# A change to a kernel

A Trainium2 kernel in Tile. Each change is traced through the code before it is run; then its result is given, and at the end why.

## The reference

~~~python
import jax, jax.numpy as jnp
from jax import lax
import numpy as np
D_MODEL = 1024
BATCH = 1
SEQ = 1024
DEPTH = 1
PLE_DIM = 256
HG_HEADS = 4
HG_DK = 128
HG_DV = 128
HG_KW = HG_HEADS * HG_DK
HG_VW = HG_HEADS * HG_DV
HG_CHUNK = 64
FOX_HEADS = 8
FOX_DH = 64
FOX_W = FOX_HEADS * FOX_DH
FOX_BLOCK = 128
D_FF = ((-(-8 * D_MODEL // 3) + 255) // 256) * 256
EPS = 1e-6
OFF_HG_Q = 0
OFF_HG_F = OFF_HG_Q + HG_KW
OFF_HG_I = OFF_HG_F + HG_KW
OFF_HG_G = OFF_HG_I + HG_VW
OFF_FOX_Q = OFF_HG_G + HG_VW
OFF_FOX_K = OFF_FOX_Q + FOX_W
OFF_FOX_V = OFF_FOX_K + FOX_W
OFF_FOX_F = OFF_FOX_V + FOX_W
OFF_GATE = OFF_FOX_F + FOX_HEADS
IN_COLS = OFF_GATE + 2 * D_MODEL
kernel_name = "hgrn2_fox_gated_hybrid"
def rms_norm(x, g):
    xf = x.astype(jnp.float32)
    y = xf * lax.rsqrt(jnp.mean(xf * xf, axis=-1, keepdims=True) + EPS)
    return (y * g.astype(jnp.float32)).astype(x.dtype)
def hgrn2_mixer(q, f_logit, i, g, lb, o_gain):
    B, S, _ = q.shape
    f32 = jnp.float32
    qf = jax.nn.silu(q.astype(f32))
    fg = lb + (1.0 - lb) * jax.nn.sigmoid(f_logit.astype(f32))
    kf = 1.0 - fg
    logf = jnp.log(fg)
    vf = i.astype(f32)
    n = S // HG_CHUNK
    def to_chunks(t, d):
        return t.reshape(B, n, HG_CHUNK, HG_HEADS, d).transpose(1, 0, 3, 2, 4)
    qc = to_chunks(qf, HG_DK)
    kc = to_chunks(kf, HG_DK)
    vc = to_chunks(vf, HG_DV)
    bc = jnp.cumsum(to_chunks(logf, HG_DK), axis=3)
    causal = jnp.tril(jnp.ones((HG_CHUNK, HG_CHUNK), dtype=bool))[:, :, None]
    def step(state, xs):
        qt, kt, vt, bt = xs
        inter = jnp.einsum('bhtc,bhcv->bhtv', qt * jnp.exp(bt), state)
        diff = bt[:, :, :, None, :] - bt[:, :, None, :, :]
        decay = jnp.exp(jnp.where(causal, diff, -jnp.inf))
        scores = jnp.einsum('bhtc,bhsc,bhtsc->bhts', qt, kt, decay)
        intra = jnp.einsum('bhts,bhsv->bhtv', scores, vt)
        b_last = bt[:, :, -1:, :]
        new_state = (jnp.exp(b_last[:, :, 0, :])[..., None] * state
                     + jnp.einsum('bhsc,bhsv->bhcv', kt * jnp.exp(b_last - bt), vt))
        return new_state, inter + intra
    s0 = jnp.zeros((B, HG_HEADS, HG_DK, HG_DV), f32)
    _, o = lax.scan(step, s0, (qc, kc, vc, bc))
    o = o.transpose(1, 0, 3, 2, 4).reshape(B, S, HG_HEADS, HG_DV)
    o = rms_norm(o, o_gain).reshape(B, S, HG_VW)
    o = o * jax.nn.silu(g.astype(f32))
    return o.astype(q.dtype)
def forgetting_attention(q, k, v, f_logit, f_bias, q_gain, k_gain):
    B, S, _ = q.shape
    f32 = jnp.float32
    def heads(t):
        return t.reshape(B, S, FOX_HEADS, FOX_DH).transpose(0, 2, 1, 3)
    qh = rms_norm(heads(q), q_gain).astype(f32)
    kh = rms_norm(heads(k), k_gain).astype(f32)
    vh = heads(v)
    logf = jax.nn.log_sigmoid(f_logit.astype(f32) + f_bias.astype(f32))
    c = jnp.cumsum(logf, axis=1).transpose(0, 2, 1)
    scale = FOX_DH ** -0.5
    outs = []
    for blk in range(S // FOX_BLOCK):
        t0 = blk * FOX_BLOCK
        t1 = t0 + FOX_BLOCK
        s = jnp.einsum('bhtd,bhsd->bhts', qh[:, :, t0:t1], kh[:, :, :t1]) * scale
        s = s + c[:, :, t0:t1, None] - c[:, :, None, :t1]
        mask = (t0 + jnp.arange(FOX_BLOCK))[:, None] >= jnp.arange(t1)[None, :]
        s = jnp.where(mask, s, -jnp.inf)
        pr = jax.nn.softmax(s, axis=-1).astype(vh.dtype)
        outs.append(jnp.einsum('bhts,bhsd->bhtd', pr, vh[:, :, :t1]))
    o = jnp.concatenate(outs, axis=2)
    return o.transpose(0, 2, 1, 3).reshape(B, S, FOX_W)
def setup_inputs(seed: int = 0) -> dict:
    key = jax.random.key(seed)
    ks = jax.random.split(key, 24)
    f32 = jnp.float32
    def w(k, shape, fan_in):
        return jax.random.normal(k, shape, f32) * (fan_in ** -0.5)
    def gain(k, shape):
        return 1.0 + 0.02 * jax.random.normal(k, shape, f32)
    return {
        "x": jax.random.normal(ks[0], (BATCH, SEQ, D_MODEL), f32),
        "p": jax.random.normal(ks[1], (DEPTH, BATCH, SEQ, PLE_DIM), f32),
        "norm_mix_g": gain(ks[2], (DEPTH, D_MODEL)),
        "w_in": w(ks[3], (DEPTH, D_MODEL, IN_COLS), D_MODEL),
        "hg_lb_logits": 0.1 * jax.random.normal(ks[4], (DEPTH + 1, HG_KW), f32),
        "hg_onorm_g": gain(ks[5], (DEPTH, HG_DV)),
        "fox_f_bias": jax.random.uniform(ks[6], (DEPTH, FOX_HEADS), f32, minval=1.0, maxval=4.0),
        "fox_q_norm_g": gain(ks[7], (DEPTH, FOX_DH)),
        "fox_k_norm_g": gain(ks[8], (DEPTH, FOX_DH)),
        "w_branch_a": w(ks[9], (DEPTH, HG_VW, D_MODEL), HG_VW),
        "w_branch_b": w(ks[10], (DEPTH, FOX_W, D_MODEL), FOX_W),
        "w_out": w(ks[11], (DEPTH, D_MODEL, D_MODEL), D_MODEL),
        "norm_ffn_g": gain(ks[12], (DEPTH, D_MODEL)),
        "w_ffn_gate": w(ks[13], (DEPTH, D_MODEL, D_FF), D_MODEL),
        "w_ffn_up": w(ks[14], (DEPTH, D_MODEL, D_FF), D_MODEL),
        "w_ffn_down": w(ks[15], (DEPTH, D_FF, D_MODEL), D_FF),
        "norm_ple_g": gain(ks[16], (DEPTH, D_MODEL)),
        "w_ple_gate": w(ks[17], (DEPTH, D_MODEL, D_MODEL), D_MODEL),
        "w_ple_proj": w(ks[18], (DEPTH, PLE_DIM, D_MODEL), PLE_DIM),
    }
def reference(x, p, norm_mix_g, w_in, hg_lb_logits, hg_onorm_g, fox_f_bias, fox_q_norm_g,
              fox_k_norm_g, w_branch_a, w_branch_b, w_out, norm_ffn_g, w_ffn_gate, w_ffn_up,
              w_ffn_down, norm_ple_g, w_ple_gate, w_ple_proj):
    lower_bounds = jnp.cumsum(jax.nn.softmax(hg_lb_logits.astype(jnp.float32), axis=0), axis=0)
    for layer in range(DEPTH):
        h = rms_norm(x, norm_mix_g[layer])
        z = h @ w_in[layer]
        y_a = hgrn2_mixer(z[..., OFF_HG_Q:OFF_HG_F], z[..., OFF_HG_F:OFF_HG_I],
                          z[..., OFF_HG_I:OFF_HG_G], z[..., OFF_HG_G:OFF_FOX_Q],
                          lower_bounds[layer], hg_onorm_g[layer])
        y_b = forgetting_attention(z[..., OFF_FOX_Q:OFF_FOX_K], z[..., OFF_FOX_K:OFF_FOX_V],
                                   z[..., OFF_FOX_V:OFF_FOX_F], z[..., OFF_FOX_F:OFF_GATE],
                                   fox_f_bias[layer], fox_q_norm_g[layer], fox_k_norm_g[layer])
        gate_a = jax.nn.sigmoid(z[..., OFF_GATE:OFF_GATE + D_MODEL])
        gate_b = jax.nn.sigmoid(z[..., OFF_GATE + D_MODEL:IN_COLS])
        merged = gate_a * (y_a @ w_branch_a[layer]) + gate_b * (y_b @ w_branch_b[layer])
        x = x + merged @ w_out[layer]
        hf = rms_norm(x, norm_ffn_g[layer])
        x = x + (jax.nn.silu(hf @ w_ffn_gate[layer]) * (hf @ w_ffn_up[layer])) @ w_ffn_down[layer]
        hp = rms_norm(x, norm_ple_g[layer])
        x = x + jax.nn.sigmoid(hp @ w_ple_gate[layer]) * (p[layer] @ w_ple_proj[layer])
    return x
_drawn_inputs = setup_inputs
def setup_inputs(seed=0):
    import zlib
    import numpy as np
    out = dict(_drawn_inputs(seed))
    spreads = {}
    factors = {'norm_mix_g': 5.052,
     'hg_lb_logits': 8.0,
     'hg_onorm_g': 7.57,
     'fox_q_norm_g': 8.0,
     'fox_k_norm_g': 8.0,
     'norm_ffn_g': 14.751,
     'norm_ple_g': 200.0,
     'w_ple_gate': 22.848,
     'p': 8.0,
     'w_ple_proj': 8.0}
    for name, (base, spread) in spreads.items():
        noise = np.random.default_rng([zlib.crc32(name.encode()), seed]).standard_normal(out[name].shape)
        drawn = base * np.exp(spread * noise) if base else spread * noise
        out[name] = __import__('jax').numpy.asarray(drawn.astype(out[name].dtype))
    for name, factor in factors.items():
        out[name] = (out[name] * factor).astype(out[name].dtype)
    return out
~~~

## The kernel

This version passes the check below. Parts that the changes do not touch are left out, as marked.

~~~python
import math
from contextlib import ExitStack
import numpy as np
import concourse.bass as bass
import concourse.tile as tile
from concourse import mybir
F32 = mybir.dt.float32
R = mybir.dt.float32r
U8 = mybir.dt.uint8
BF = mybir.dt.bfloat16
AF = mybir.ActivationFunctionType
ALU = mybir.AluOpType
AX = mybir.AxisListType
PSUM = bass.MemoryType.PSUM
DRAM = bass.MemoryType.DRAM
P = 128
T = 1024
D = 1024
KT = D // P
HALF = 512
D_FF = 2816
NFF = D_FF // P
NPAIR = NFF // 2
HG_HEADS = 4
PAIRS = 4
EPS = 1e-6
NEG = -1.0e30
WIDE = 17 * 64
PAD = 72
LEVELS = (64, 32, 16, 8, 4, 2, 1)
BIG = 2.0 ** 64
TINY = 2.0 ** -40
U_IN = 0
N_IN = 44
U_BR = U_IN + N_IN
U_OUT = U_BR + 8
U_GATE = U_OUT + 8
U_UP = U_GATE + NFF
U_DOWN = U_UP + NFF
U_PG = U_DOWN + NFF
U_PP = U_PG + 8
N_UNITS = U_PP + 2
C_ID, C_ONE, C_BLK, C_NH, C_SM = 0, 128, 129, 131, 163
S_MIX, S_FFN, S_PLE, S_LB, S_ON, S_GQ, S_GK, S_FB = 0, 8, 16, 24, 32, 33, 34, 35
N_SM = 43
GATES_BEFORE = ((7, 2), (18, 2), (22, 2))
NS = 6 + 2 + 3 + 1
NZ = 3
NW = 6
N_CONST = C_SM + N_SM
M_NAT, M_DIAG, M_TR, N_MASK = 896, 1024, 1280, 1408
def layer(ctx, tc, xT, pT, wts, wf_in, consts, masks, outT):
    nc = tc.nc
    dma = nc.sync.dma_start
    act = nc.scalar.activation
    tt = nc.vector.tensor_tensor
    stt = nc.vector.scalar_tensor_tensor
    ptt = nc.gpsimd.tensor_tensor
    pts = nc.gpsimd.tensor_scalar
    mm = nc.tensor.matmul
    const = ctx.enter_context(tc.tile_pool(name="const", bufs=1))
    const.tile([P, PAD], F32, name="pad")
    edge = ctx.enter_context(tc.tile_pool(name="edge", bufs=1, side="right"))
    edge.tile([P, 120], F32, name="edge")
    xpool = ctx.enter_context(tc.tile_pool(name="xpool", bufs=32))
    wpool = ctx.enter_context(tc.tile_pool(name="wpool", bufs=3))
    psum = ctx.enter_context(tc.tile_pool(name="psum", bufs=2, space=PSUM))
    dram = ctx.enter_context(tc.tile_pool(name="dram", bufs=1, space=DRAM))
    def bank(tag, bufs):
        return psum.tile([P, HALF], F32, tag=tag, bufs=bufs, name=f"ps_{tag}")
# ... lines 71 to 73 left out
    cf = const.tile([P, N_CONST], F32, name="cf")
# ... lines 75 to 81 left out
    def wide(tag, dt, bufs=None):
        return wpool.tile([P, WIDE], dt, tag=tag, bufs=bufs, name=tag)
    def fetch(u):
        if u not in raws:
            t = wide("raw", F32, 2)
            raws[u] = t[:, 0:D]
            if u in (16, 17):
                raws[u] = t[:, 0:4 * 264]
                v = raws[u].rearrange("p (k c) -> p k c", c=264)
                dma(v[:, :, 0:256], wts[u].rearrange("p (k c) -> p k c", c=256))
                dma(v[:, :, 256:264],
                    wf_in.rearrange("p (k c) -> p k c", c=8)[:, (u - 16) * 4:(u - 15) * 4])
            else:
                dma(raws[u], wts[u])
    def prep(u, pool=None, tag="w", bufs=None):
        if u in splits:
            return
        fetch(u)
        raw = raws.pop(u)
        if pool is None:
            hi, lo = [wide(t, R)[:, 0:raw.shape[1]] for t in ("whi", "wlo")]
        else:
            hi, lo = [pool.tile([P, D], R, tag=tag + t, name=t, bufs=bufs) for t in ("hi", "lo")]
        nc.scalar.copy(hi, raw)
        tt(lo, raw, hi.bitcast(F32), ALU.subtract)
        splits[u] = (hi, lo)
# ... lines 108 to 121 left out
    def weight(u, ahead=2):
        for i in range(pos[u], min(pos[u] + ahead + 1, len(order))):
            if (order[i] < U_GATE) == (u < U_GATE):
                prep(order[i])
        return splits.pop(u)
    def mm3(ps, w, x, k, first, last, more=False):
        mm(ps, w[0], x[0], start=first, stop=False, skip_group_check=more)
        mm(ps, w[0], x[1], start=False, stop=False, skip_group_check=more)
        mm(ps, w[1], x[0], start=False, stop=last, skip_group_check=more)
    def project(u, xs, banks):
        hi, lo = weight(u)
        for h in range(2):
            n = len(xs[h])
            for k in range(n):
                s = slice(k * P, (k + 1) * P)
                mm3(banks[h], (hi[:, s], lo[:, s]), xs[h][k], k, k == 0, k == n - 1)
    def split_scaled(src, gain, h):
        hi = xpool.tile([P, HALF], R, tag="x", name="xhi")
        lo = xpool.tile([P, HALF], R, tag="x", name="xlo")
        act(hi, src, AF.Copy if gain is None else AF.Identity,
            scale=1.0 if gain is None else gain)
        if gain is None:
            tt(lo, src, hi.bitcast(F32), ALU.subtract)
        else:
            stt(lo, src, gain, hi.bitcast(F32), ALU.mult, ALU.subtract)
        return hi, lo
    def broadcast_rows(r8, h, ps):
        for q in range(4):
            c = h * 4 + q
            nc.tensor.transpose(ps[:, q * P:(q + 1) * P],
                                r8[:, c:c + 1].broadcast_to([P, P]), ident)
    def rms_stats(acc, bank, tag="r8"):
        ps = bank()
        for b in range(8):
            mm(ps[:, b:b + 1], acc[:, b * P:(b + 1) * P], ones1, start=True, stop=True)
        nat = const.tile([P, 8], F32, tag="nat", name="nat")
        r8 = const.tile([P, 8], F32, tag=tag, name="r8")
        nc.vector.tensor_scalar(nat, ps[:, 0:8], 1.0 / D, EPS, ALU.mult, ALU.add)
        ptt(r8, nat, neghalf[:, 0:8], ALU.pow)
        return r8
    def rms_spread(r8, bank):
        rb = const.tile([P, T], F32, tag="rb", name="rb")
        for h in range(2):
            pr = bank()
            broadcast_rows(r8, h, pr)
            nc.scalar.copy(rb[:, h * HALF:(h + 1) * HALF], pr)
        return rb
    hv = lambda t, h: t[:, h * HALF:(h + 1) * HALF]
# ... lines 170 to 172 left out
    zpool = zstack.enter_context(tc.tile_pool(name="zpool", bufs=3, side="right"))
    dma(cf, consts)
    hstack = ExitStack()
    hg = hstack.enter_context(tc.tile_pool(name="hg", bufs=2, side="right"))
    page = lambda tag, bufs=None: hg.tile([P, T], F32, tag=tag, bufs=bufs, name=tag)
    w2 = lambda: hg.tile([P, HALF], F32, tag="w2", bufs=NW, name="w2")
    cm = hg.tile([P, 12 * P], U8, tag="cm", bufs=1, name="cm")
    def halves(t):
        return [hv(t, 0), hv(t, 1)]
    def skew(t, off, *dims):
        return bass.AP(t.tensor, t.offset + off, [list(t.ap[0])] + [list(d) for d in dims])
    hT = [[], []]
    hR = []
    acc = const.tile([P, T], F32, tag="rb", name="acc")
    def v_banks():
        return [zbank() for _ in range(3)] + [mbank() for _ in range(3)] + [abank() for _ in range(2)]
    def v_products(u, kk, k, banks, odd):
        hi, lo = splits[u]
        w = slice(kk * HALF, (kk + 1) * HALF)
# ... lines 192 to 202 left out
    raw = wide("raw", F32, 2)[:, 0:D]
    w0 = [wide(t, R)[:, 0:D] for t in ("whi", "wlo")]
    splits[order[0]] = w0
    for k in range(KT):
        xr = zpool.tile([P, T], F32, tag="z", name="xr") if k % 6 < 3 else page("w4", 3)
# ... lines 208 to 235 left out
    for c in range(8):
        t = w2() if c < 4 else hg.tile([P, HALF], F32, tag=("Kt", "Qt")[c % 2], name="vraw")
        (nc.scalar.copy if c % 2 else nc.vector.tensor_copy)(t, vb[c])
        vraw.append(t)
    mfa = zpool.tile([P, T], F32, tag="z", name="mfa")
    dma(mfa, masks[:, 0:T])
    mfb = zpool.tile([P, T], F32, tag="z", name="mfb")
# ... lines 243 to 245 left out
    identb = const.tile([P, P], BF, name="identb")
    nc.vector.tensor_copy(identb, ident)
    mnat = const.tile([P, P], BF, name="mnat")
    nc.vector.tensor_copy(mnat, mfa[:, M_NAT:M_NAT + P])
    mtr = const.tile([P, P], BF, name="mtr")
    nc.vector.tensor_copy(mtr, mfb[:, M_TR - T:M_TR - T + P])
    lb = const.tile([P, 4], F32, name="lb")
    oml = const.tile([P, 4], F32, name="oml")
    le = const.tile([P, 8], F32, name="le")
    lm = const.tile([P, 4], F32, name="lm")
# ... lines 256 to 264 left out
    gq8 = const.tile([P, 1], F32, name="gq8")
    nc.vector.tensor_scalar(gq8, sm[:, S_GQ:S_GQ + 1], 0.125, None, ALU.mult)
    def zproj(u, dst=None):
        hi, lo = weight(u)
        if dst is None:
            z = zpool.tile([P, T], F32, tag="z", name="z")
# ... lines 271 to 286 left out
    def defer(n, fn):
        deferred.append([n, fn])
    def run_deferred():
        for d in deferred:
            d[0] -= 1
        while deferred and deferred[0][0] <= 0:
            deferred.pop(0)[1]()
    def fill(n):
        debt[0] += n
        while debt[0] >= 1 and stream:
            debt[0] -= 1
            if next(stream[0], stream) is stream:
                stream.pop(0)
    def drain():
        debt[0] = 0.0
        while stream:
            fill(1)
        while deferred:
            deferred.pop(0)[1]()
        debt[0] = 0.0
    ya = dram.tile([HALF, T], F32, name="ya")
    yb = dram.tile([HALF, T], F32, name="yb")
    S = hg.tile([P, T], F32, tag="S", bufs=1, name="S")
# ... lines 310 to 313 left out
    def hg_project(h):
        Fp, Qp = page("F"), page("Q")
        yield from zproj(4 + h, halves(Fp))
        for i, _ in enumerate(zproj(h, halves(Qp))):
            if i == 2 * KT - 1:
                heads.append([Fp, Qp, page("b")])
            yield
# ... lines 321 to 342 left out
    def hg_project_gate(g):
        Gp = [page("G"), page("G")]
        gain.append([t.rearrange("p (c n d) -> p c n d", n=2, d=P) for t in Gp])
        for done in nproj(12 + 2 * g):
            for c, ps in done:
                act(Gp[c // 4][:, c % 4 * 256:c % 4 * 256 + 256], ps, AF.Identity,
                    scale=rx8[:, c:c + 1])
            yield
    def hg_decay(h, Fp, Qp, b):
        act(Fp, Fp, AF.Sigmoid)
        t = zpool.tile([P, T], F32, tag="z", name="t")
        act(t, Qp, AF.Sigmoid)
        nc.vector.tensor_scalar(Fp, Fp, oml[:, h:h + 1], lb[:, h:h + 1], ALU.mult, ALU.add)
        M = zpool.tile([P, T], F32, tag="z", name="M")
# ... lines 357 to 365 left out
        K = page("K", 1)
# ... lines 367 to 372 left out
    def hg_gain(Gp):
        for g in range(2):
            t = w2().rearrange("p (c d) -> p c d", d=P)
            act(t, Gp[g], AF.Sigmoid)
            tt(Gp[g], Gp[g], t, ALU.mult)
    tail = []
    def hg_mix(rate, h, K, bK, Fp, Qp, b):
        for li, hf in enumerate(LEVELS):
# ... lines 381 to 383 left out
            Kt = hg.tile([P, HALF], F32, tag="Kt", name="Kt")
            Qt = hg.tile([P, HALF], F32, tag="Qt", name="Qt")
# ... lines 386 to 433 left out
        E = page("w4", 3)
# ... lines 435 to 444 left out
        KH = hg.tile([P, 8, P], F32, tag="w4", bufs=3, name="KH")
# ... lines 446 to 453 left out
        el = const.tile([P, 8], F32, tag="el", name="el")
# ... lines 455 to 458 left out
        for g in range(2):
# ... lines 460 to 465 left out
            for q in range(n):
                c = g * 4 + q
                s = hg.tile([P, P], F32, tag="st", bufs=8, name="st")
# ... lines 469 to 473 left out
        nat = const.tile([P, 8], F32, tag="nat", name="nat")
        r8 = const.tile([P, 8], F32, tag="r8", name="r8")
# ... lines 476 to 494 left out
        def scale():
            Gp = [t[:, :, h % 2] for t in gain[h // 2]]
            if h + 1 < HG_HEADS:
                hg_gain(Gp)
            for g in range(2):
                yn.append(w2())
                for q in range(4):
                    c = g * 4 + q
                    qs = slice(q * P, (q + 1) * P)
                    stt(yn[g][:, qs], ob[g][:, qs], r8[:, c:c + 1], Gp[g][:, q], ALU.mult, ALU.mult)
        def finish():
            for g in range(2):
                ps = mbank()
                for q in range(4):
                    qs = slice(q * P, (q + 1) * P)
                    nc.tensor.transpose(ps[:, qs], yn[g][:, qs], ident)
                y = w2()
                act(y, ps, AF.Identity, scale=sm[:, S_ON:S_ON + 1])
                dma(ya[h * P:(h + 1) * P, g * HALF:(g + 1) * HALF], y)
# ... lines 514 to 522 left out
    qd = [dram.tile([PAIRS, P, T], F32, name="qd") for i in range(2)]
    crow = dram.tile([16, T], F32, name="crow")
    def fox_gates(fl):
        e = const.tile([P, 64], F32, name="fe")
# ... lines 527 to 547 left out
    def fox_project(g, i, half):
        gates = (g, i) == (0, 0)
        if gates:
            fl = const.tile([P, 64], F32, name="fl")
        for done in nproj(16 + 4 * i + 2 * g, 264 if gates else 256):
            for c, ps in done:
                if c % 4 == 0:
                    z = zpool.tile([P, T], F32, tag="z", name="zn")
# ... lines 556 to 562 left out
            if done and c % 4 == 3:
                ss = const.tile([P, 16], F32, tag="nat16", name="ss")
                r16 = const.tile([P, 16], F32, tag="r16", name="r16")
# ... lines 566 to 573 left out
                def store(c=c, z=z, r16=r16):
                    for h in range(2):
                        z3 = hv(z, h).rearrange("p (a d) -> p a d", d=64)
                        tt(z3, z3, r16[:, h * 8:h * 8 + 8].unsqueeze(2).broadcast_to([P, 8, 64]),
                           ALU.mult)
                    for n in range(2):
                        dma(qd[i][2 * g + n, :, c // 4 * HALF:c // 4 * HALF + HALF].rearrange(
                                "p (c d) -> p c d", d=P),
                            z.rearrange("p (c n d) -> p c n d", n=2, d=P)[:, :, n])
                defer(7, store)
            yield
    gd = dram.tile([NS * P, T], F32, name="gd")
    def gate_spill(n, pool):
        j, ab = gorder[n]
        t = [pool.tile([P, HALF], F32, tag="w2", bufs=NW if pool is hg else 4, name="gst") for h in range(2)]
        for i, _ in enumerate(zproj(28 + ab * 8 + j, t)):
            if i % KT == KT - 1:
                h = i // KT
                dma(gd[n * P:(n + 1) * P, h * HALF:(h + 1) * HALF], t[h])
            yield
    vhd = dram.tile([HG_HEADS, P, T], F32, name="vhd")
    vfd = dram.tile([2, PAIRS, P, T], F32, name="vfd")
    Fp, Qp = page("F"), page("Q")
    tiles = [(order[4], Fp), (order[5], Qp)]
    banks = []
    for i, (u, t) in enumerate(tiles):
        hi, lo = weight(u)
        for h in range(2):
# ... lines 602 to 608 left out
            if i == 0 and h == 1:
# ... lines 610 to 612 left out
                rr = const.tile([P, 8], F32, name="rr")
# ... lines 614 to 653 left out
    fstack = ExitStack()
    fx = fstack.enter_context(tc.tile_pool(name="fx", bufs=2, side="right", reuse_waits="tile"))
    f2 = lambda dt=F32: fx.tile([P, HALF], dt, tag="w2", bufs=4, name="w2")
    fb = lambda t: t.bitcast(F32)
    QA = [fx.tile([P, T], R, tag=f"QA{i}", bufs=1, name="QA") for i in range(2)]
    KA = [fx.tile([P, T], R, tag=f"KA{i}", bufs=1, name="KA") for i in range(2)]
    QB = [fx.tile([P, T], R, tag=f"QB{i}", bufs=1, name="QB") for i in range(2)]
    KB = [fx.tile([P, T], R, tag=f"KB{i}", bufs=1, name="KB") for i in range(2)]
    VH = fx.tile([P, 8 * 192], R, tag="VH", bufs=1, name="VH")
    VL = fx.tile([P, 8 * 192], R, tag="VL", bufs=1, name="VL")
# ... lines 664 to 668 left out
    staged = {}
    def fox_load(pr):
        for i in range(2):
            z = zpool.tile([P, T], F32, tag="z", name="zt")
            dma(z, qd[i][pr])
            staged[pr, i] = z
    def fox_norm(pr, i):
        z = staged[pr, i]
        hi = fx.tile([P, T], R, tag="stg", bufs=2, name="hi")
# ... lines 678 to 703 left out
    def fox_values(pr):
        for i, t in enumerate((VH, VL)):
            src = vfd[i, pr]
            f = fb(t)
            dma(f[:, 0:64], src[:, 0:64])
            dma(f[:, 1472:1536], src[:, 960:1024])
            dma(f[:, 128:1472].rearrange("p (n w) -> p n w", w=192)[:, :, 0:P],
                src[:, 64:960].rearrange("p (n w) -> p n w", w=P))
    def fox_mix(pr, steps, before):
# ... lines 713 to 715 left out
        u = const.tile([P, 16], F32, tag="u", name="u")
        u2 = const.tile([P, 8], F32, tag="u2", name="u2")
        for a in range(2):
            for b in range(8):
                tb = slice(b * P, (b + 1) * P)
                for g in range(1 if b < 4 else 2):
# ... lines 722 to 727 left out
                    if diag:
                        mm(ps[:, n - P:n], identb, mnat, start=False, stop=True)
                    dst = u[:, a * 8 + b:a * 8 + b + 1] if g == 0 else u2[:, a * 4 + b - 4:a * 4 + b - 3]
                    nc.vector.tensor_reduce(dst, ps[:, 0:n], axis=AX.X, op=ALU.max, negate=True)
                    if before:
                        before.pop(0)()
                    fill(0.6)
            tt(u[:, a * 8 + 4:a * 8 + 8], u[:, a * 8 + 4:a * 8 + 8], u2[:, a * 4:a * 4 + 4], ALU.min)
# ... lines 736 to 738 left out
        uh = fx.tile([16, P], R, tag="uh", bufs=1, name="uh")
        ul = fx.tile([16, P], R, tag="ul", bufs=1, name="ul")
# ... lines 741 to 746 left out
        LAG = 3
        HEAD = 0
        count = 0
        late = []
        for h in range(2):
# ... lines 752 to 754 left out
            def weigh():
                i, a, off, n, ph, pl = pend.pop(0)
                vs = slice(i * 192 + a * 64, i * 192 + a * 64 + P)
                mm(av[a][:, off:], VH[:, vs], ph[:, 0:n], start=i == 0, stop=False)
                mm(av[a][:, off:], VL[:, vs], ph[:, 0:n], start=False, stop=False)
                mm(av[a][:, off:], VH[:, vs], pl[:, 0:n], start=False, stop=i == nblk - 1)
            for i in range(nblk):
# ... lines 762 to 765 left out
                for a in range(2):
# ... lines 767 to 772 left out
                    p = fx.tile([P, HALF], F32, tag="p", bufs=2, name="p")
                    ph = fx.tile([P, HALF], R, tag="ph", bufs=3, name="ph")
                    pl = fx.tile([P, HALF], R, tag="pl", bufs=3, name="pl")
# ... lines 776 to 799 left out
            def divide(q, h=h, den=den, y=y):
                s = slice(q * P, (q + 1) * P)
                nc.vector.reciprocal(den[:, s], den[:, s])
                tt(y[:, s], y[:, s], den[:, s], ALU.mult)
                if q == 3:
                    dma(yb[pr * P:(pr + 1) * P, h * HALF:(h + 1) * HALF], y)
# ... lines 806 to 808 left out
    def gate_project(j, ab, pool):
        if pool is zpool:
            t = yield from zproj(28 + ab * 8 + j)
            gates[j, ab] = [hv(t, 0), hv(t, 1)]
        else:
            t = [pool.tile([P, HALF], F32, tag=f"g{h}", name="g") for h in range(2)]
            yield from zproj(28 + ab * 8 + j, t)
            gates[j, ab] = t
# ... lines 817 to 845 left out
    gp = gstack.enter_context(tc.tile_pool(name="gp", bufs=16, reuse_waits="tile"))
    tstack = ExitStack()
    tp = tstack.enter_context(tc.tile_pool(name="tp", bufs=2, side="right", reuse_waits="tile"))
    ys = {}
    def load_y(n):
        h, k = n // 8, n % 8
        t = tp.tile([P, HALF], F32, tag="y", bufs=NY, name="y")
        dma(t, (ya if k < 4 else yb)[k % 4 * P:(k % 4 + 1) * P, h * HALF:(h + 1) * HALF])
        ys[n] = t
    NY = 6
# ... lines 856 to 866 left out
    def load_gates(j):
        for n in range(2 * j, min(2 * j + 2, NS)):
            t = [gp.tile([P, HALF], F32, tag=f"g{h}", name="g") for h in range(2)]
            for h in range(2):
                dma(t[h], gd[n * P:(n + 1) * P, h * HALF:(h + 1) * HALF])
            gates[gorder[n]] = t
# ... lines 873 to 875 left out
    for j in range(8):
        hi, lo = weight(U_BR + j)
        load_gates(j + 2)
        for h in range(2):
# ... lines 880 to 888 left out
            t1 = tp.tile([P, HALF], F32, tag="t1", name="t1")
            t2 = tp.tile([P, HALF], F32, tag="t2", name="t2")
# ... lines 891 to 893 left out
            mh = gp.tile([P, HALF], R, tag=f"g{h}", name="mh")
            ml = gp.tile([P, HALF], R, tag=f"g{h}", name="ml")
# ... lines 896 to 900 left out
    x1d = dram.tile([D, T], F32, name="x1d")
    qstack = ExitStack()
    xq = qstack.enter_context(tc.tile_pool(name="xq", bufs=10, side="right", reuse_waits="tile"))
    ostack = ExitStack()
    op = ostack.enter_context(tc.tile_pool(name="op", bufs=3, side="right", reuse_waits="tile"))
    slots = []
    def xslot():
        n = len(slots)
        if n < 32:
            t = xpool.tile([P, HALF], R, tag="x", name="xo")
        elif n < 42:
            t = xq.tile([P, HALF], R, tag="x", name="xo")
        else:
            t = xb.tile([P, HALF], R, tag="x", name="xo")
        slots.append(t)
        return t
    def split_to(src, gain, hi, lo):
        if gain is None:
            nc.scalar.copy(hi, src)
            tt(lo, src, hi.bitcast(F32), ALU.subtract)
        else:
            act(hi, src, AF.Identity, scale=gain)
            stt(lo, src, gain, hi.bitcast(F32), ALU.mult, ALU.subtract)
        return hi, lo
    fB = {n: [None] * 4 for n in ("b11", "b21", "b22", "t1", "t2", "t3", "t4")}
    w5 = lambda: op.tile([P, HALF], F32, tag="w5", bufs=3, name="w5")
    def out_project(j):
        t = op.tile([P, T], F32, tag="x1", bufs=3, name="x1")
        dma(t, xT[j * P:(j + 1) * P, :])
        banks = [zbank(), zbank()]
# ... lines 931 to 940 left out
        return t
    def operand(n, k, src, gain):
        fB[n][k] = split_to(src, gain, xslot(), xslot())
    def operands_upper(k, xa):
        ga = sm[:, S_FFN + k:S_FFN + k + 1]
        operand("b11", k, hv(xa, 0), ga)
        d = w5()
        tt(d, hv(xa, 1), hv(xa, 0), ALU.subtract)
        operand("t1", k, d, ga)
        nc.vector.tensor_scalar(d, d, ga, None, ALU.mult)
        return d
    def operands_lower(k, xa, xc, d):
        ga = sm[:, S_FFN + k:S_FFN + k + 1]
        gc = sm[:, S_FFN + k + 4:S_FFN + k + 5]
        operand("b21", k, hv(xc, 0), gc)
        operand("b22", k, hv(xc, 1), gc)
        stt(d, hv(xc, 1), gc, d, ALU.mult, ALU.subtract)
        operand("t2", k, d, None)
        e = w5()
        nc.vector.tensor_scalar(e, hv(xa, 1), ga, None, ALU.mult)
        stt(e, hv(xc, 1), gc, e, ALU.mult, ALU.subtract)
        operand("t3", k, e, None)
        stt(d, hv(xc, 0), gc, d, ALU.mult, ALU.subtract)
        operand("t4", k, d, None)
    acc = const.tile([P, T], F32, tag="rb", name="acc")
# ... lines 966 to 974 left out
    xb = bstack.enter_context(tc.tile_pool(name="xb", bufs=14, reuse_waits="tile"))
    d = operands_upper(3, xa)
    order_pe = tc.manual_schedule(engines={mybir.EngineType.PE})
    order_pe.__enter__()
    astack = ExitStack()
    ap = astack.enter_context(tc.tile_pool(name="ap", bufs=2, reuse_waits="tile"))
    sd = dram.tile([NPAIR, P, 4 * HALF], F32, name="sd")
    hb = dram.tile([7, NPAIR, P, HALF], F32, name="hb")
    B11, B21, B22, T1, T2, T3, T4 = range(7)
    S2, S3, S4, S1 = range(4)
    w6 = lambda: bp.tile([P, HALF], F32, tag="w6", name="w6")
    def down_sums(kp, q):
        t = bp.tile([P, 4, 256], F32, tag="sw", bufs=1, name="sw")
        for i in range(2):
            src = wts[U_DOWN + 2 * kp + i].rearrange("p (b c) -> p b c", b=2)
            dma(t[:, 2 * i:2 * i + 2, :], src[:, :, q * 256:(q + 1) * 256])
        ptt(t[:, 3], t[:, 1], t[:, 3], ALU.add)
        ptt(t[:, 1], t[:, 0], t[:, 1], ALU.subtract)
        ptt(t[:, 0], t[:, 3], t[:, 0], ALU.subtract)
        ptt(t[:, 2], t[:, 2], t[:, 0], ALU.subtract)
        dst = sd[kp].rearrange("p (b c) -> p b c", b=4)
        dma(dst[:, :, q * 256:(q + 1) * 256], t)
    def store_hidden(kp, even, b21, b22):
        b11, b12, t1 = even
        dma(hb[B21, kp], b21)
        dma(hb[B22, kp], b22)
        ptt(b12, b22, b12, ALU.subtract)
        dma(hb[T3, kp], b12)
        t2 = w6()
        ptt(t2, b22, t1, ALU.subtract)
        dma(hb[T2, kp], t2)
        t4 = w6()
        ptt(t4, b21, t2, ALU.subtract)
        dma(hb[T4, kp], t4)
    w7 = lambda: ap.tile([P, HALF], F32, tag="w7", bufs=4, name="w7")
    def ffn_weights(f):
        rp = wpool if f % 2 == 0 else ap
        rg = rp.tile([P, D], F32, tag="raw", bufs=2, name="rg")
        dma(rg, wts[U_GATE + f])
        ru = rp.tile([P, D], F32, tag="raw", bufs=2, name="ru")
        dma(ru, wts[U_UP + f])
        g = split_to(rg, None, wide("whi", R)[:, 0:D],
                     wide("wlo", R)[:, 0:D])
        u = split_to(hv(ru, 1), None, hv(wide("whi", R)[:, 0:D], 0),
                     hv(wide("wlo", R)[:, 0:D], 0))
        ptt(hv(ru, 1), hv(ru, 0), hv(ru, 1), ALU.add)
        ptt(hv(ru, 0), hv(rg, 0), hv(ru, 0), ALU.subtract)
        tt(hv(rg, 0), hv(ru, 1), hv(rg, 0), ALU.subtract)
        tt(hv(rg, 1), hv(rg, 1), hv(rg, 0), ALU.subtract)
        a = split_to(ru, None, ap.tile([P, D], R, tag="shi", name="sahi"),
                     ap.tile([P, D], R, tag="slo", name="salo"))
        b = split_to(rg, None, ap.tile([P, D], R, tag="shi", name="sbhi"),
                     ap.tile([P, D], R, tag="slo", name="sblo"))
        return {"a11": (g, 0), "a12": (g, 1), "a22": (u, 0), "s3": (a, 0), "s1": (a, 1),
                "s2": (b, 0), "s4": (b, 1)}
    def block(n, w, x):
        (hi, lo), half = w
        ps = (zbank, mbank)[n % 2]()
        for k in range(4):
            s = slice(half * HALF + k * P, half * HALF + (k + 1) * P)
            mm3(ps, (hi[:, s], lo[:, s]), x[k], k, k == 0, k == 3)
        return ps
    wnext = ffn_weights(0)
    operands_lower(3, xa, xc, d)
    ostack.close()
    bp = astack.enter_context(tc.tile_pool(name="bp", bufs=9, reuse_waits="tile"))
    for f in range(NFF):
        w = wnext
        p1, p5 = w7(), w7()
        nc.scalar.copy(p1, block(f, w["a11"], fB["b11"]))
        q5 = block(f + 1, w["s1"], fB["t1"])
        nc.scalar.copy(p5, q5)
        c11, u2, u4 = w6(), w6(), w6()
# ... lines 1048 to 1051 left out
        if f == 0:
            rb = rms_spread(r8, abank)
        tt(u4, q5, u2, ALU.add)
        tt(c11, c11, hv(rb, 0), ALU.mult)
        if f + 1 < NFF:
            wnext = ffn_weights(f + 1)
        tt(u4, block(f, w["s4"], fB["b22"]), u4, ALU.add)
        tt(u4, u4, hv(rb, 1), ALU.mult)
        tt(u2, block(f + 1, w["s3"], fB["t3"]), u2, ALU.add)
        ptt(p5, u2, p5, ALU.add)
        for s, h in ((c11, 0), (u4, 1)):
            act(s, s, AF.Silu)
            ptt(s, s, hv(rb, h), ALU.mult)
        tt(u2, block(f, w["a22"], fB["t4"]), u2, ALU.add)
        tt(c11, c11, u2, ALU.mult)
        tt(u4, u4, p5, ALU.mult)
        down_sums(f // 2, f % 2)
        if f % 2 == 0:
            dma(hb[B11, f // 2], c11)
            t1 = w6()
            ptt(t1, u4, c11, ALU.subtract)
            dma(hb[T1, f // 2], t1)
            even = (c11, u4, t1)
        else:
            store_hidden(f // 2, even, c11, u4)
    astack.close()
    bstack.close()
    qstack.close()
    x1p = ctx.enter_context(tc.tile_pool(name="x1p", bufs=8, side="right", reuse_waits="tile"))
    dq = ctx.enter_context(tc.tile_pool(name="dq", bufs=4, reuse_waits="tile"))
    dp = ctx.enter_context(tc.tile_pool(name="dp", bufs=4, reuse_waits="tile"))
    hp = [[None] * KT, [None] * KT]
    x1 = []
    acc = const.tile([P, T], F32, tag="rb", name="acc")
    started = set()
    def residual_norm(j, h, t):
        hp[h][j] = split_scaled(t, sm[:, S_PLE + j:S_PLE + j + 1], h)
        if h not in started:
            started.add(h)
            act(hv(acc, h), t, AF.Square)
        else:
            sq = dp.tile([P, HALF], F32, tag="o", bufs=4, name="sq")
            act(sq, t, AF.Square)
            ptt(hv(acc, h), hv(acc, h), sq, ALU.add)
    lower = lambda kp, i, half: wts[U_DOWN + 2 * kp + i][:, half * HALF:(half + 1) * HALF]
    summed = lambda kp, i: sd[kp][:, i * HALF:(i + 1) * HALF]
    products = [
        (lambda kp: lower(kp, 0, 0), B11, 0, True, [(0, 1), (1, 0), (1, 1)], []),
        (lambda kp: summed(kp, S2), T2, 1, True, [(0, 1)], []),
        (lambda kp: lower(kp, 1, 0), B21, 0, False, [(0, 0)], [(0, 0)]),
        (lambda kp: summed(kp, S3), T3, 1, False, [(1, 1)], []),
        (lambda kp: summed(kp, S1), T1, 0, True, [(1, 1)], [(1, 1)]),
        (lambda kp: lower(kp, 1, 1), T4, 1, False, [(1, 0)], [(1, 0)]),
        (lambda kp: summed(kp, S4), B22, 0, False, [(0, 1)], [(0, 1)]),
    ]
    todo = [(p, kp) for p in range(7) for kp in range(NPAIR)]
    def down_operands(p, kp):
        raw = dp.tile([P, D], F32, tag="dr", name="dr")
        dma(hv(raw, 0), products[p][0](kp))
        dma(hv(raw, 1), hb[products[p][1], kp])
        return split_to(raw, None, wide("whi", R)[:, 0:D], wide("wlo", R)[:, 0:D])
    pT2 = [[], []]
    wp = []
    def ple_operands():
        for k in range(2):
            t = wide("raw", F32, 2)[:, 0:D]
            dma(t, pT[k * P:(k + 1) * P, :])
            for h in range(2):
                pT2[h].append(split_to(hv(t, h), None,
                                       dq.tile([P, HALF], R, tag="ph", name="ph"),
                                       dq.tile([P, HALF], R, tag="pl", name="pl")))
            prep(U_PP + k, dq, "pp", 2)
            wp.append(splits.pop(U_PP + k))
    ready = [down_operands(*todo[i]) for i in range(2)]
    second = [abank(), abank(), mbank(), mbank()]
    banks = [[zbank(), zbank(), zbank(), mbank()], second]
    for n, (p, kp) in enumerate(todo):
        hi, lo = ready.pop(0)
        if n + 2 < len(todo):
            ready.append(down_operands(*todo[n + 2]))
        elif n + 2 == len(todo):
            prep(U_PG)
        if n == 3:
            for j in range(8):
                t = x1p.tile([P, T], F32, tag="x1", name="x1")
                dma(t, x1d[j * P:(j + 1) * P, :])
                x1.append(t)
        if n == 4 * NPAIR:
            ple_operands()
        if n == 6 * NPAIR:
            fetch(U_PG)
            fetch(U_PG + 1)
        _, _, g, begin, into, done = products[p]
        for jj in range(4):
            s = slice(jj * P, (jj + 1) * P)
            mm3(banks[g][jj], (hi[:, s], lo[:, s]), (hv(hi, 1), hv(lo, 1)), kp, begin and kp == 0,
                kp == NPAIR - 1, not begin)
        if kp == NPAIR - 1:
            for fh, th in into:
                for jj in range(4):
                    t = hv(x1[fh * 4 + jj], th)
                    tt(t, banks[g][jj], t, ALU.add)
            for fh, th in done:
                for jj in range(4):
                    residual_norm(fh * 4 + jj, th, hv(x1[fh * 4 + jj], th))
    def ple_project(j):
        bp = [(mbank, abank)[j % 2 ^ 1]() for h in range(2)]
        s = slice(j * P, (j + 1) * P)
        for h in range(2):
            for k in range(2):
                mm3(bp[h], (wp[k][0][:, s], wp[k][1][:, s]), pT2[h][k], k, k == 0, k == 1)
        return bp
    def gate_products(w, bank, h, ks=range(KT)):
        for i, k in enumerate(ks):
            s = slice(k * P, (k + 1) * P)
            mm3(bank, (w[0][:, s], w[1][:, s]), hp[h][k], k, i == 0, i == KT - 1)
    def ple_finish(j, bg, bp):
        for h in range(2):
            t = dp.tile([P, HALF], F32, tag="o", bufs=4, name="o")
            tt(t, bg[h], hv(rb, h), ALU.mult)
            act(t, t, AF.Sigmoid)
            tt(t, bp[h], t, ALU.mult)
            tt(t, t, hv(x1[j], h), ALU.add)
            dma(outT[j * P:(j + 1) * P, h * HALF:(h + 1) * HALF], t)
    bps = [ple_project(0)]
# ... lines 1177 to 1193 left out
def _tiles(w):
    k, n = w.shape
    return w.reshape(k // P, P, n // P, P).transpose(2, 1, 0, 3).reshape(n // P, P, k)
# ... lines 1197 to 1213 left out
def kernel(**inputs):
# ... lines 1215 to 1249 left out
    args = [nc.dram_tensor(k, v.shape, mybir.dt.from_np(v.dtype), kind="ExternalInput").ap()
            for k, v in arrays.items()]
    args.append(nc.dram_tensor("outT", (D, T), F32, kind="ExternalOutput").ap())
# ... lines 1253 to 1257 left out
~~~

## The check

Each version is built for the chip and then run in the instruction-level simulator with its race detector on. The run must end, and the outputs must be finite and agree with the reference within bounds. A version can fail by a data race, a semaphore race, a deadlock, NaN or inf, wrong values, a read of memory that it has not written, or a refusal by the build. The simulator fills memory that was never written with NaN and refuses most reads of bytes that still belong to an earlier tile. Tile gives a tile its slot at its first write; tiles of one tag take their slots in the order in which the code first writes them, while other ready work may be reordered; a deadlock over slots is found when the kernel is built. The race detector takes semaphore waits and drains, with what follows from them, as order. Queue order serves between TensorE's matmuls and transposes, except in the row-tile case below; on another engine it does not order a compute instruction's write after an earlier compute instruction's read, whatever the distance. It also counts as data races, when nothing orders them, two engines on one PSUM bank and 32-partition quadrant, reads included; two matmuls from different row tiles of one tiling mode into one bank and quadrant; and two Pool instructions in which different Q7 cores both read or both write the same 16 partitions, the cores being counted from each operand's start partition. A wait on an engine's compute instruction covers its earlier compute instructions. Most reads of SBUF or PSUM bytes last written under another tensor's name are refused, padding included.

## Change 1, to the kernel above

~~~diff
--- before.py
+++ after.py
@@ -666,6 +666,29 @@
         nc.gpsimd.memset(fb(KA[i][64:96, :]), 1.0)
     nc.gpsimd.memset(fb(VH).rearrange("p (n w) -> p n w", w=192)[:, :, 64:128], 1.0)
     nc.gpsimd.memset(fb(VL).rearrange("p (n w) -> p n w", w=192)[:, :, 64:128], 0.0)
+    sd = dram.tile([4, NPAIR, P, HALF], F32, name="sd")
+    wsum = fstack.enter_context(tc.tile_pool(name="wsum", bufs=6, reuse_waits="tile"))
+    S2, S3, S4, S1 = range(4)
+    def down_sums():
+        for kp in range(NPAIR):
+            t = {}
+            for n, (i, b) in (("21", (1, 0)), ("22", (1, 1)), ("11", (0, 0)), ("12", (0, 1))):
+                t[n] = wsum.tile([P, HALF], F32, tag="sw", name="sw")
+                dma(t[n], wts[U_DOWN + 2 * kp + i][:, b * HALF:(b + 1) * HALF])
+            yield
+            ptt(t["22"], t["21"], t["22"], ALU.add)
+            yield
+            ptt(t["21"], t["11"], t["21"], ALU.subtract)
+            dma(sd[S1, kp], t["22"])
+            yield
+            ptt(t["11"], t["22"], t["11"], ALU.subtract)
+            dma(sd[S3, kp], t["21"])
+            yield
+            ptt(t["12"], t["12"], t["11"], ALU.subtract)
+            dma(sd[S2, kp], t["11"])
+            yield
+            dma(sd[S4, kp], t["12"])
+    wsums = down_sums()
     staged = {}
     def fox_load(pr):
         for i in range(2):
@@ -731,6 +754,7 @@
                     nc.vector.tensor_reduce(dst, ps[:, 0:n], axis=AX.X, op=ALU.max, negate=True)
                     if before:
                         before.pop(0)()
+                    next(wsums, None)
                     fill(0.6)
             tt(u[:, a * 8 + 4:a * 8 + 8], u[:, a * 8 + 4:a * 8 + 8], u2[:, a * 4:a * 4 + 4], ALU.min)
         fill(5)
@@ -978,34 +1002,53 @@
     order_pe.__enter__()
     astack = ExitStack()
     ap = astack.enter_context(tc.tile_pool(name="ap", bufs=2, reuse_waits="tile"))
-    sd = dram.tile([NPAIR, P, 4 * HALF], F32, name="sd")
     hb = dram.tile([7, NPAIR, P, HALF], F32, name="hb")
     B11, B21, B22, T1, T2, T3, T4 = range(7)
-    S2, S3, S4, S1 = range(4)
     w6 = lambda: bp.tile([P, HALF], F32, tag="w6", name="w6")
-    def down_sums(kp, q):
-        t = bp.tile([P, 4, 256], F32, tag="sw", bufs=1, name="sw")
-        for i in range(2):
-            src = wts[U_DOWN + 2 * kp + i].rearrange("p (b c) -> p b c", b=2)
-            dma(t[:, 2 * i:2 * i + 2, :], src[:, :, q * 256:(q + 1) * 256])
-        ptt(t[:, 3], t[:, 1], t[:, 3], ALU.add)
-        ptt(t[:, 1], t[:, 0], t[:, 1], ALU.subtract)
-        ptt(t[:, 0], t[:, 3], t[:, 0], ALU.subtract)
-        ptt(t[:, 2], t[:, 2], t[:, 0], ALU.subtract)
-        dst = sd[kp].rearrange("p (b c) -> p b c", b=4)
-        dma(dst[:, :, q * 256:(q + 1) * 256], t)
-    def store_hidden(kp, even, b21, b22):
-        b11, b12, t1 = even
-        dma(hb[B21, kp], b21)
-        dma(hb[B22, kp], b22)
-        ptt(b12, b22, b12, ALU.subtract)
-        dma(hb[T3, kp], b12)
-        t2 = w6()
-        ptt(t2, b22, t1, ALU.subtract)
-        dma(hb[T2, kp], t2)
-        t4 = w6()
-        ptt(t4, b21, t2, ALU.subtract)
-        dma(hb[T4, kp], t4)
+    stores = []
+    def hidden_sums(f, upper, lower):
+        kp = f // 2
+        if f % 2 == 0:
+            t1 = w6()
+            ptt(t1, lower, upper, ALU.subtract)
+            even[:] = [lower, t1]
+            stores.extend([(hb[B11, kp], upper), (hb[T1, kp], t1)])
+        else:
+            b12, t1 = even
+            t2, t4 = w6(), w6()
+            ptt(b12, lower, b12, ALU.subtract)
+            ptt(t2, lower, t1, ALU.subtract)
+            ptt(t4, upper, t2, ALU.subtract)
+            stores.extend([(hb[B21, kp], upper), (hb[B22, kp], lower), (hb[T3, kp], b12),
+                           (hb[T2, kp], t2), (hb[T4, kp], t4)])
+    def store_hidden():
+        while stores:
+            dma(*stores.pop(0))
+    block_of = lambda kp, i, half: wts[U_DOWN + 2 * kp + i][:, half * HALF:(half + 1) * HALF]
+    summed = lambda kp, i: sd[i, kp]
+    products = [
+        (lambda kp: block_of(kp, 0, 0), B11, 0, True, [(0, 1), (1, 0), (1, 1)], []),
+        (lambda kp: summed(kp, S2), T2, 1, True, [(0, 1)], []),
+        (lambda kp: block_of(kp, 1, 0), B21, 0, False, [(0, 0)], [(0, 0)]),
+        (lambda kp: summed(kp, S3), T3, 1, False, [(1, 1)], []),
+        (lambda kp: summed(kp, S1), T1, 0, True, [(1, 1)], [(1, 1)]),
+        (lambda kp: block_of(kp, 1, 1), T4, 1, False, [(1, 0)], [(1, 0)]),
+        (lambda kp: summed(kp, S4), B22, 0, False, [(0, 1)], [(0, 1)]),
+    ]
+    todo = [(p, kp) for p in range(7) for kp in range(NPAIR)]
+    loaded = []
+    ready = []
+    def down_load(n):
+        p, kp = todo[n]
+        raw = (wide("raw", F32, 2)[:, 0:D] if n < 2 else
+               dp.tile([P, D], F32, tag="dr", name="dr"))
+        dma(hv(raw, 0), products[p][0](kp))
+        dma(hv(raw, 1), hb[products[p][1], kp])
+        loaded.append(raw)
+    def down_split():
+        ready.append(split_to(loaded.pop(0), None, wide("whi", R)[:, 0:D],
+                              wide("wlo", R)[:, 0:D]))
+    even = []
     w7 = lambda: ap.tile([P, HALF], F32, tag="w7", bufs=4, name="w7")
     def ffn_weights(f):
         rp = wpool if f % 2 == 0 else ap
@@ -1037,7 +1080,8 @@
     wnext = ffn_weights(0)
     operands_lower(3, xa, xc, d)
     ostack.close()
-    bp = astack.enter_context(tc.tile_pool(name="bp", bufs=9, reuse_waits="tile"))
+    sstack = ExitStack()
+    bp = sstack.enter_context(tc.tile_pool(name="bp", bufs=11, side="right", reuse_waits="tile"))
     for f in range(NFF):
         w = wnext
         p1, p5 = w7(), w7()
@@ -1055,6 +1099,11 @@
         tt(c11, c11, hv(rb, 0), ALU.mult)
         if f + 1 < NFF:
             wnext = ffn_weights(f + 1)
+        else:
+            down_load(0)
+            down_load(1)
+            down_split()
+        store_hidden()
         tt(u4, block(f, w["s4"], fB["b22"]), u4, ALU.add)
         tt(u4, u4, hv(rb, 1), ALU.mult)
         tt(u2, block(f + 1, w["s3"], fB["t3"]), u2, ALU.add)
@@ -1065,23 +1114,17 @@
         tt(u2, block(f, w["a22"], fB["t4"]), u2, ALU.add)
         tt(c11, c11, u2, ALU.mult)
         tt(u4, u4, p5, ALU.mult)
-        down_sums(f // 2, f % 2)
-        if f % 2 == 0:
-            dma(hb[B11, f // 2], c11)
-            t1 = w6()
-            ptt(t1, u4, c11, ALU.subtract)
-            dma(hb[T1, f // 2], t1)
-            even = (c11, u4, t1)
-        else:
-            store_hidden(f // 2, even, c11, u4)
+        if f + 1 == NFF:
+            down_split()
+        hidden_sums(f, c11, u4)
     astack.close()
     bstack.close()
-    qstack.close()
-    x1p = ctx.enter_context(tc.tile_pool(name="x1p", bufs=8, side="right", reuse_waits="tile"))
     dq = ctx.enter_context(tc.tile_pool(name="dq", bufs=4, reuse_waits="tile"))
     dp = ctx.enter_context(tc.tile_pool(name="dp", bufs=4, reuse_waits="tile"))
+    out_tile = lambda: dp.tile([P, HALF], F32, tag="o", name="o")
+    out_tile()
+    dp.tile([P, D], F32, tag="pad", bufs=1, name="pad")
     hp = [[None] * KT, [None] * KT]
-    x1 = []
     acc = const.tile([P, T], F32, tag="rb", name="acc")
     started = set()
     def residual_norm(j, h, t):
@@ -1090,26 +1133,9 @@
             started.add(h)
             act(hv(acc, h), t, AF.Square)
         else:
-            sq = dp.tile([P, HALF], F32, tag="o", bufs=4, name="sq")
+            sq = out_tile()
             act(sq, t, AF.Square)
             ptt(hv(acc, h), hv(acc, h), sq, ALU.add)
-    lower = lambda kp, i, half: wts[U_DOWN + 2 * kp + i][:, half * HALF:(half + 1) * HALF]
-    summed = lambda kp, i: sd[kp][:, i * HALF:(i + 1) * HALF]
-    products = [
-        (lambda kp: lower(kp, 0, 0), B11, 0, True, [(0, 1), (1, 0), (1, 1)], []),
-        (lambda kp: summed(kp, S2), T2, 1, True, [(0, 1)], []),
-        (lambda kp: lower(kp, 1, 0), B21, 0, False, [(0, 0)], [(0, 0)]),
-        (lambda kp: summed(kp, S3), T3, 1, False, [(1, 1)], []),
-        (lambda kp: summed(kp, S1), T1, 0, True, [(1, 1)], [(1, 1)]),
-        (lambda kp: lower(kp, 1, 1), T4, 1, False, [(1, 0)], [(1, 0)]),
-        (lambda kp: summed(kp, S4), B22, 0, False, [(0, 1)], [(0, 1)]),
-    ]
-    todo = [(p, kp) for p in range(7) for kp in range(NPAIR)]
-    def down_operands(p, kp):
-        raw = dp.tile([P, D], F32, tag="dr", name="dr")
-        dma(hv(raw, 0), products[p][0](kp))
-        dma(hv(raw, 1), hb[products[p][1], kp])
-        return split_to(raw, None, wide("whi", R)[:, 0:D], wide("wlo", R)[:, 0:D])
     pT2 = [[], []]
     wp = []
     def ple_operands():
@@ -1122,20 +1148,34 @@
                                        dq.tile([P, HALF], R, tag="pl", name="pl")))
             prep(U_PP + k, dq, "pp", 2)
             wp.append(splits.pop(U_PP + k))
-    ready = [down_operands(*todo[i]) for i in range(2)]
+    down_load(2)
+    down_load(3)
+    x1 = [None] * KT
+    xorder = [jj + 4 * b for jj in range(4) for b in range(2)]
+    lazy = []
+    def add_bank(j, h, bank):
+        t = hv(x1[j], h)
+        tt(t, bank, t, ALU.add)
     second = [abank(), abank(), mbank(), mbank()]
     banks = [[zbank(), zbank(), zbank(), mbank()], second]
     for n, (p, kp) in enumerate(todo):
         hi, lo = ready.pop(0)
+        if n + 4 < len(todo):
+            down_load(n + 4)
         if n + 2 < len(todo):
-            ready.append(down_operands(*todo[n + 2]))
+            down_split()
         elif n + 2 == len(todo):
             prep(U_PG)
-        if n == 3:
-            for j in range(8):
-                t = x1p.tile([P, T], F32, tag="x1", name="x1")
-                dma(t, x1d[j * P:(j + 1) * P, :])
-                x1.append(t)
+        if n == 2:
+            store_hidden()
+            sstack.close()
+            qstack.close()
+            x1p = ctx.enter_context(tc.tile_pool(name="x1p", bufs=8, side="right",
+                                                 reuse_waits="tile"))
+        if 2 <= n <= 16 and n % 2 == 0:
+            j = xorder.pop(0)
+            x1[j] = x1p.tile([P, T], F32, tag="x1", name="x1")
+            dma(x1[j], x1d[j * P:(j + 1) * P, :])
         if n == 4 * NPAIR:
             ple_operands()
         if n == 6 * NPAIR:
@@ -1147,13 +1187,16 @@
             mm3(banks[g][jj], (hi[:, s], lo[:, s]), (hv(hi, 1), hv(lo, 1)), kp, begin and kp == 0,
                 kp == NPAIR - 1, not begin)
         if kp == NPAIR - 1:
-            for fh, th in into:
-                for jj in range(4):
-                    t = hv(x1[fh * 4 + jj], th)
-                    tt(t, banks[g][jj], t, ALU.add)
+            for jj in range(4):
+                for fh, th in into:
+                    lazy.append(lambda j=fh * 4 + jj, th=th, b=banks[g][jj]: add_bank(j, th, b))
             for fh, th in done:
                 for jj in range(4):
-                    residual_norm(fh * 4 + jj, th, hv(x1[fh * 4 + jj], th))
+                    lazy.append(lambda j=fh * 4 + jj, th=th: residual_norm(j, th, hv(x1[j], th)))
+        if lazy:
+            lazy.pop(0)()
+    while lazy:
+        lazy.pop(0)()
     def ple_project(j):
         bp = [(mbank, abank)[j % 2 ^ 1]() for h in range(2)]
         s = slice(j * P, (j + 1) * P)
@@ -1167,7 +1210,7 @@
             mm3(bank, (w[0][:, s], w[1][:, s]), hp[h][k], k, i == 0, i == KT - 1)
     def ple_finish(j, bg, bp):
         for h in range(2):
-            t = dp.tile([P, HALF], F32, tag="o", bufs=4, name="o")
+            t = out_tile()
             tt(t, bg[h], hv(rb, h), ALU.mult)
             act(t, t, AF.Sigmoid)
             tt(t, bp[h], t, ALU.mult)
~~~

### Trace

1. Hunks, in the diff's order.
 - Before `staged`: `sd` moves earlier and becomes `[4, NPAIR, P, HALF]`. A pool `wsum` (6 slots of 2 KiB) and a generator `down_sums` are added.
 - `fox_mix`: one `next(wsums, None)` per tensor_reduce.
 - FFN set-up: the old `down_sums(kp, q)` goes. `hidden_sums` and `stores` defer the `hb` writes. `products` and `todo` move up; `down_load` and `down_split` come with them in place of `down_operands`.
 - `bp` goes to the right side with 11 slots, under `sstack`.
 - FFN loop: at f=21, two `down_load` calls and two `down_split` calls. `store_hidden()` now runs once per f.
 - After the loop: `out_tile`, a pad tile, prefetch four ahead, `x1p` opened at n=2, and `x1` tiles loaded at n=2..16.
 - Bank additions and `residual_norm` go through `lazy`.
 - `ple_finish` uses `out_tile()`.

2. Does the generator finish? Each kp has 5 yields, so the end is reached on call 56. One `fox_mix` gives 2·(4·1+4·2)=24 calls, and four pairs give 96. All eleven kp are issued before `sd` is read.

3. `wsum` slots. kp=0 takes slots 0–3. kp=1 takes 4 and 5, then needs two of kp=0's. "21" is last read by `dma(sd[S3, kp], t["21"])` and "22" by the S1 store and the third ptt, all traced before kp=1's loads. No cycle arises here. The four ptt work in place on SBUF tiles from the same partition 0, legal for Pool. Whether the left side has 12 KiB free in the fox phase cannot be added up, since several pools' tiles are in lines left out.

4. What does each sum hold? The old code loaded unit i into `t[:, 2 * i:2 * i + 2, :]` with b as the inner index. So t0=(i0,b0), t1=(i0,b1), t2=(i1,b0), t3=(i1,b1).
 - Old S1 = t1+t3 = (0,1)+(1,1).
 - Old S3 = t0−t1 = (0,0)−(0,1).
 - Old S2 = S1−(0,0).
 - Old S4 = t2−S2 = (1,0)−S2.

5. The new table is `("21", (1, 0)), ("22", (1, 1)), ("11", (0, 0)), ("12", (0, 1))`, read as `wts[U_DOWN + 2 * kp + i][:, b * HALF:(b + 1) * HALF]`. So "21" is (i1,b0) and "12" is (i0,b1).
 - New S1 = "21"+"22" = (1,0)+(1,1).
 - New S3 = "11"−"21" = (0,0)−(1,0).
 - New S2 = S1−(0,0).
 - New S4 = "12"−S2 = (0,1)−S2.
 The blocks (1,0) and (0,1) have changed places in all four sums.

6. Could the products have been relabelled to match? Their table is as before: `block_of(kp, 1, 0)` times B21 is finished into quarter (0,0) on top of `block_of(kp, 0, 0)` times B11. In that quarter C11 = A11·B11 + A12·B21. So (i1,b0) is A12, i being the contraction half and b the output half, and A21 is (i0,b1). The scheme needs S1 = A21+A22, which the old sums gave. The new ones give A12+A22.

7. Could the hidden sums compensate? `hidden_sums`, even f: `t1 = lower − upper` = b12−b11. Odd f: T3 = b22−b12, T2 = b22−t1, T4 = b21−t2. These equal the old formulas, so nothing swaps back. The direct operands A11, A12 and A22 are unchanged.

8. Size of the error. C22 = A11·B11 + S2·T2 + S3·T3 + S1·T1. With T2 = b22−b12+b11, the swap of A21 for A12 in S1, S2 and S3 changes the coefficients by (A12−A21) times (T2 − T3 + T1). That is (A12−A21)·b12, because T2−T3 = b11 and T1 = b12−b11. So C22 comes out with A12·b12 in place of A21·b12. The two blocks are different random parts of `w_ffn_down`, so the error is of the order of the term itself. It is finite.

9. C12 takes S2·T2, S1·T1 and S4·B22. C21 takes S2·T2, S3·T3 and T4 with A22. These are wrong too. Only C11 is untouched.

10. Could something fail sooner? `w6` slots: an even/odd pair uses 9 tiles (c11,u2,u4,t1 and c11,u2,u4,t2,t4). Tiles 9 and 10 of the next pair fill the 11 slots; tile 11 (u4) needs an old slot. u4 is first written after `rb`-time lines by `tt(u4, q5, u2, ALU.add)`, and the first even c11 was stored in the odd f's `store_hidden()`. Tile 13 (odd c11) may reuse even u4, whose T3 store is traced in the even f before. It closes.

11. `whi`/`wlo` at f=21, 3 slots each: g and u of f=21 hold two, the first `down_split()` takes the third, and the second comes after `block(f, w["a22"], ...)`, the last use of u; g's last use is earlier. `wpool` "raw" is free, since f=21 is odd and took its raws from `ap`. `dp` is first used by `down_load(2)`, after it is opened.

12. Are `hb` reads after their writes? `down_load(0)` and `(1)` read B11 of kp=0 and 1, stored long before. B11 of kp=10 is stored at f=21 and read at n=6. The last stores are issued at n=2; the first read of T2 of kp=10 is for n=21, loaded at n=17. `sstack.close()` follows them, then `qstack.close()`, in LIFO order on the right.

13. Lazy additions. p=0 ends at n=10 and queues 12, popped at n=10..21. p=1's four go at n=22..25. p=2 ends at n=32 and its four additions go by n=35, before p=4 restarts group 0 at n=44. p=3's go at n=43..46, p=4's at 54..57. p=6 starts at n=66. No product's bank is continued before its addition is traced, and Tile orders the accesses.

14. `x1` loads: `xorder` is 0,4,1,5,2,6,3,7 at n=2,4,…,16. The first pops need j=0 at n=10, 4 at n=11, 1 at n=13, 5 at n=14, 2 at n=16, 6 at n=17, 3 at n=19 and 7 at n=20. All are loaded first. The lambdas bind j, th and b as defaults.

15. Weighing: the wrong block labels in `down_sums` act on every schedule and in every kp, giving finite wrong values in three output quarters. Nothing printed shows a race, a deadlock or an unwritten read before that. The remaining risk is space in the fox phase, which cannot be totalled. The forecast is that the run ends and the outputs disagree with the reference.

Verdict before the run: it gives wrong values (chance of passing: 3 in 100).

### Result

The version gave wrong values.

~~~text
output 0 (1, 1024, 1024): relative error 8.535e-01 (under 2e-2 is asked for); farthest at (0, 551, 526): 422.6684875488281 for -387.9134216308594
~~~

## Trying a fix

Steps 5 to 8 found this fault: `down_sums` loads "21" from (1, 0) and "12" from (0, 1). The finite relative error 8.535e-01 over output 0, and 422.6684875488281 against -387.9134216308594 at (0, 551, 526), fit it. Each label needs the other's block.

~~~diff
--- before.py
+++ after.py
@@ -673,5 +673,5 @@
         for kp in range(NPAIR):
             t = {}
-            for n, (i, b) in (("21", (1, 0)), ("22", (1, 1)), ("11", (0, 0)), ("12", (0, 1))):
+            for n, (i, b) in (("21", (0, 1)), ("22", (1, 1)), ("11", (0, 0)), ("12", (1, 0))):
                 t[n] = wsum.tile([P, HALF], F32, tag="sw", name="sw")
                 dma(t[n], wts[U_DOWN + 2 * kp + i][:, b * HALF:(b + 1) * HALF])
~~~

With the labels exchanged, S1 = (0,1)+(1,1), S3 = (0,0)-(0,1), S2 = S1-(0,0) and S4 = (1,0)-S2, as in the version that passed. Tile order, six `wsum` slots, sizes and Pool operands stay the same, so no new space or slot risk arises. The run already ended without a race or a refusal. The bank additions recount as complete before each reuse. A second wrong value hidden by the first is the small remaining risk. Chance of passing: 95 in 100.

The patched version passed the check.

The run confirms that exchanging the two index pairs is enough for the check; the patched version was not run on a chip. The patch cures the fault and gives up no overlap and no part of the change. The printed `products` table and `hidden_sums` need no matching edit. The run also bears out the forecast that the first wrong value hid no second one that the check would refuse.

## Why change 1 failed

The deciding rule comes from the code's arithmetic: `products` uses some blocks of `w_ffn_down` directly, and these fix which index is the contraction half. Every sum that shares a quarter with them has to follow the same order. Before the change no labels were needed: the unit index placed each pair of blocks through `t[:, 2 * i:2 * i + 2, :]`, and the four `ptt` lines followed that layout. A chip would compute the same wrong sums (not run).

The trace in hindsight. The forecast was right, by the real cause. Step 5 decided it by evaluating all four sums under the new labels; step 6 fixed the labels from the product table, and step 8's (A12−A21)·b12 recounts correctly. The counts of steps 2, 13 and 14 hold as well.

Step 15 is false in "finite wrong values in three output quarters". That holds for the down product only: the PLE norm and gate read all features of a token, so the final output's fourth quarter is wrong too.

The space doubt of steps 3 and 15 rested on left-out lines. The build, which both versions passed with the same pools, settles it; the patched version, different only in the two index pairs, bears out what steps 10 to 14 found on slots, store order and deferred bank additions.

To carry over. When a block-matrix scheme's operand loads are rewritten under names such as "12" and "21", derive each index pair from a product that uses that block directly. Where none does, as for "21" here, the indices of the blocks that are used directly fix it. Then expand one output quarter with the new sums.
